# Transformer encoder layer: attention, Hyena convolution by DFT, squared-ReLU MLP

A Trainium2 kernel in Tile, and a series of changes to it. Each change is traced through the code, then its result is given.

The kernel normalises the input, projects q, k, v and the Hyena branch, runs attention, convolves by DFT matmuls, mixes both branches through `w_out`, and applies an MLP whose first product uses seven block products. Most large matmuls split their fp32 operands into `F32R` high and low parts and sum three products in PSUM with `mm3`. Side work is written as generators, such as `filter_taps`, `u_proj` and `att_part`, which the main loops advance step by step. Intermediates pass between phases through DRAM tiles such as `k.taps_d`, `k.h_d` and `k.H_d`. The tile framework orders the engines by tracked reads and writes, and each tag's `bufs` slots and PSUM banks limit how far a loop runs ahead.

## The inputs

The reference program's inputs, by name, type and shape:

~~~text
x: float32 [1, 2048, 1024]
norm1_g: float32 [1, 1024]
w_in: float32 [1, 1024, 2304]
q_norm_g: float32 [1, 64]
k_norm_g: float32 [1, 64]
hy_conv_w: float32 [1, 3, 1536]
hy_conv_b: float32 [1, 1536]
filt_w1: float32 [1, 33, 64]
filt_b1: float32 [1, 64]
filt_w2: float32 [1, 64, 64]
filt_b2: float32 [1, 64]
filt_w3: float32 [1, 64, 64]
filt_b3: float32 [1, 64]
filt_w4: float32 [1, 64, 2048]
filt_freq: float32 [1, 64]
filt_deltas: float32 [1, 2048]
hy_skip_d: float32 [1, 2, 512]
attn_out_g: float32 [1, 512]
hy_out_g: float32 [1, 512]
w_out: float32 [1, 1024, 1024]
norm2_g: float32 [1, 1024]
w_mlp_in: float32 [1, 1024, 4096]
w_mlp_out: float32 [1, 4096, 1024]
final_g: float32 [1024]
~~~

## The kernel

This version passes the check below. Parts that the changes do not touch are left out, as marked.

~~~python
import math
from contextlib import ExitStack
from itertools import chain, islice
import numpy as np
import concourse.bass as bass
import concourse.tile as tile
from concourse import mybir
from concourse.masks import make_identity
F32 = mybir.dt.float32
F32R = mybir.dt.float32r
I32 = mybir.dt.int32
AF = mybir.ActivationFunctionType
ALU = mybir.AluOpType
AX = mybir.AxisListType
PSUM = bass.MemoryType.PSUM
DRAM = bass.MemoryType.DRAM
P = 128
SEQ = 2048
DM = 1024
NT = SEQ // P
ND = DM // P
HD = 64
NQ = 8
NKV = 2
G = NQ // NKV
QW = NQ * HD
HYW = 512
DFF = 4096
EPS = 1e-6
RSQRT_BITS = float(0x5F3759DF)
def f32(ap):
    return ap.bitcast(F32)
class Ctx:
    pass
def setup(tc, ctx, a):
# ... lines 36 to 38 left out
    k.cpool = ctx.enter_context(tc.tile_pool(name="cpool", bufs=1))
    k.dram = ctx.enter_context(tc.tile_pool(name="dram", bufs=1, space=DRAM))
    k.ident = k.cpool.tile([P, P], F32, name="ident")
    make_identity(nc, k.ident)
    k.identr = k.cpool.tile([P, P], F32R, name="identr")
    nc.vector.tensor_copy(out=k.identr[:], in_=k.ident[:])
    k.q_d = k.dram.tile([NQ, P, SEQ], F32, name="q_d")
    k.k_d = k.dram.tile([NKV, 2, P, SEQ], F32, name="k_d")
    k.v_d = k.dram.tile([NT, P, NKV, P], F32, name="v_d")
    k.aT_d = k.dram.tile([2, DM, SEQ], F32, name="aT_d")
    k.att_d = k.dram.tile([SEQ, QW], F32, name="att_d")
    k.tw_d = k.dram.tile([2, 17, P, 2, 3, P], F32, name="tw_d")
    k.h_d = k.dram.tile([SEQ, DM], F32, name="h_d")
    k.taps_d = k.dram.tile([2, HYW, 2 * SEQ], F32, name="taps_d")
    k.nrm_d = k.dram.tile([2, HYW], F32, name="nrm_d")
    k.F_d = k.dram.tile([2, 17, P, 2, HYW], F32, name="F_d")
    k.z_d = [k.dram.tile([HYW, SEQ], F32, name=f"z_d{i}") for i in range(2)]
    k.uw_d = k.dram.tile([3 * HYW // P, P, 2, ND, P], F32, name="uw_d")
    k.h2_d = k.dram.tile([SEQ, DM], F32, name="h2_d")
    k.mo_d = k.dram.tile([7, P, 4, 512], F32, name="mo_d")
    k.H_d = k.dram.tile([2, DFF // 512, 4, P, 2, 2, 2, P], F32, name="H_d")
    k.u_d = k.dram.tile([3 * HYW, SEQ], F32, name="u_d")
    return k
def sbuf(k, name, bufs=1, **kw):
    return k.tc.tile_pool(name=name, bufs=bufs, reuse_waits="tile", **kw)
RS = lambda *a: rstd_from_root(*a)
class Banks:
    def __init__(self, k, name, single, double=()):
# ... lines 67 to 69 left out
        self.cm = k.tc.tile_pool(name=name, bufs=1, space=PSUM, reuse_waits="tile")
    def __enter__(self):
        self.pool = self.cm.__enter__()
        return self
    def __exit__(self, *e):
        return self.cm.__exit__(*e)
    def get(self, tag, name, dtype=F32):
        shape = [P, 2, 512] if tag in self.double else [P, 512]
        return self.pool.tile(shape, dtype, name=name, tag=tag, bufs=self.bufs[tag])
def rstd_of(k, pool, ssq, n, width, name):
    nc = k.nc
    y = pool.tile([P, width], F32, name=name + "y")
    r = pool.tile([P, width], F32, name=name)
    e = pool.tile([P, width], F32, name=name + "e")
# ... lines 84 to 91 left out
def rstd_from_root(k, pool, ssq, n, width, name):
    nc = k.nc
    y = pool.tile([P, width], F32, name=name + "y")
    r = pool.tile([P, width], F32, name=name)
    e = pool.tile([P, width], F32, name=name + "e")
    nc.vector.tensor_scalar(out=y[:], in0=ssq, scalar1=1.0 / n, scalar2=EPS, op0=ALU.mult, op1=ALU.add)
    nc.scalar.activation(out=e[:], in_=y[:], func=AF.Sqrt)
    nc.vector.reciprocal(out=r[:], in_=e[:])
    nc.vector.tensor_mul(out=e[:], in0=r[:], in1=r[:])
    nc.vector.scalar_tensor_tensor(out=e[:], in0=e[:], scalar=-0.5, in1=y[:], op0=ALU.mult, op1=ALU.mult)
    nc.vector.scalar_tensor_tensor(out=r[:], in0=e[:], scalar=1.5, in1=r[:], op0=ALU.add, op1=ALU.mult)
    return r
def spaced(gen, n):
    for i, _ in enumerate(gen):
        yield
        if i % n == n - 1:
            yield
def mixed(a, na, b, nb):
    while True:
        for gen, n, other in ((a, na, b), (b, nb, a)):
            for _ in range(n):
                if next(gen, "done") == "done":
                    yield from other
                    return
                yield
def pump(gen, n=1):
    for _ in range(n):
        if gen is None or next(gen, "done") == "done":
            return
def mm3(k, out, l_hi, l_lo, r_hi, r_lo, start, stop):
    mm = k.nc.tensor.matmul
    mm(out, l_hi, r_hi, start=start, stop=False)
    mm(out, l_hi, r_lo, start=False, stop=False)
    mm(out, l_lo, r_hi, start=False, stop=stop)
XL, FL = 1, 3
def qkv_proj(k, pa, ps, side):
    nc, a = k.nc, k.a
    x, w_in = a["x"][0], a["w_in"][0]
    k.g1 = k.cpool.tile([P, ND], F32, name="g1")
    nc.scalar.dma_start(out=k.g1[:], in_=a["norm1_g"][0].rearrange("(d p) -> p d", p=P),
                        allow_slow_non_contiguous=True)
    qkg = pa.tile([P, 2, HD], F32, name="qkg", bufs=1)
# ... lines 134 to 136 left out
    unit = pa.tile([P, HD], F32, name="unit", bufs=1)
    nc.gpsimd.memset(unit[:], 0.0)
    nc.gpsimd.memset(unit[:, 0:1], 1.0)
    W = QW + 2 * NKV * HD
    wh = pa.tile([P, ND, W], F32R, name="wh", bufs=1)
    wl = pa.tile([P, ND, W], F32R, name="wl", bufs=1)
    def load_w(c0, c1):
        for d in range(ND):
            raw = pa.tile([P, c1 - c0], F32, name=f"wraw{c0}", bufs=2)
            nc.sync.dma_start(out=raw[:], in_=w_in[d * P:(d + 1) * P, c0:c1])
            nc.scalar.mul(out=wh[:, d, c0:c1], in_=raw[:], mul=k.g1[:, d:d + 1])
            nc.vector.scalar_tensor_tensor(out=wl[:, d, c0:c1], in0=raw[:], scalar=k.g1[:, d:d + 1],
                                           in1=f32(wh[:, d, c0:c1]), op0=ALU.mult, op1=ALU.subtract)
    def load_x(t):
        xt = pa.tile([P, DM], F32, name="xt", bufs=2)
        nc.sync.dma_start(out=xt[:], in_=x[t * P:(t + 1) * P, :])
        return xt
    def normed(t, xt):
        xs = pa.tile([P, DM], F32, name="xs", bufs=XL + 1)
        ssq = pa.tile([P, 1], F32, name="ssq")
        nc.scalar.activation(out=xs[:], in_=xt[:], func=AF.Square, accum_out=ssq[:])
        r = RS(k, pa, ssq[:], DM, 1, "rstd")
        nc.scalar.mul(out=xs[:], in_=xt[:], mul=r[:])
        return xs
    def turned(t, xs):
        hi = pa.tile([P, ND, P], F32R, name="ah", bufs=2)
        lo = pa.tile([P, ND, P], F32R, name="al", bufs=2)
# ... lines 164 to 172 left out
        return hi, lo
    def project(hi, lo, c0, cw):
        o = ps.get("qk", "qkv")
        for d in range(ND):
            mm3(k, o[:, :cw], hi[:, d], lo[:, d], wh[:, d, c0:c0 + cw], wl[:, d, c0:c0 + cw], d == 0, d == ND - 1)
        return o
    NH = NQ + NKV
    def taken(t, oq, okv):
        y = pa.tile([P, NH, HD], F32, name="y", bufs=2)
        nc.scalar.copy(out=y[:, :NQ], in_=oq[:].rearrange("p (h e) -> p h e", e=HD))
        nc.scalar.copy(out=y[:, NQ:], in_=okv[:, :P].rearrange("p (h e) -> p h e", e=HD))
        vhl = pa.tile([P, NKV, 2, HD], F32R, name="vhl")
# ... lines 185 to 188 left out
        z = pa.tile([P, NH, HD], F32, name="z", bufs=2)
        nc.scalar.activation(out=z[:, :NQ], in_=oq[:].rearrange("p (h e) -> p h e", e=HD), func=AF.Square)
        nc.scalar.activation(out=z[:, NQ:], in_=okv[:, :P].rearrange("p (h e) -> p h e", e=HD), func=AF.Square)
        cs = pa.tile([P, 2, HD], F32, name="cs", bufs=2)
# ... lines 193 to 196 left out
        w = pa.tile([P, NH, HD], F32, name="w", bufs=2)
        nc.gpsimd.tensor_mul(out=w[:], in0=y[:], in1=cs[:, 0:1].to_broadcast([P, NH, HD]))
        return y, z, w, cs
    def norm_rope(t, y, z, w, cs):
        ss = pa.tile([P, NH], F32, name="ss")
# ... lines 202 to 212 left out
        hl = pa.tile([P, NH, 2, HD], F32R, name="hl", bufs=FL)
# ... lines 214 to 216 left out
    def twice(hl):
        kk = pa.tile([P, NKV, 2, 2, HD], F32R, name="kk", bufs=FL - 1)
# ... lines 219 to 222 left out
    def finish(t, hl, kk, g):
# ... lines 224 to 227 left out
        qs = pa.tile([P, 4, P], F32R, name="qs", bufs=3)
# ... lines 229 to 270 left out
def u_proj(k, pu, ps):
# ... lines 272 to 274 left out
    H, NB = 512, 4
    cw = pu.tile([P, 3, nct], F32, name="cw", bufs=1)
    nc.sync.dma_start(out=cw[:], in_=a["hy_conv_w"][0].rearrange("w (c p) -> p w c", p=P),
                      allow_slow_non_contiguous=True)
    cb = pu.tile([P, nct], F32, name="cb", bufs=1)
    nc.sync.dma_start(out=cb[:], in_=a["hy_conv_b"][0].rearrange("(c p) -> p c", p=P),
                      allow_slow_non_contiguous=True)
    edge = pu.tile([P, nct, 2], F32, name="edge", bufs=1)
    def load_a(b, d):
        t = pu.tile([P, 2, H], F32R, name="aT", bufs=ND)
        nc.sync.dma_start(out=f32(t[:]), in_=k.aT_d[:, d * P:(d + 1) * P, b * H:(b + 1) * H].rearrange("a p t -> p a t"))
        return t
    def load_w(b, ct):
        w = pu.tile([P, 2, ND, P], F32R, name="uw", bufs=2)
        if b:
            nc.sync.dma_start(out=f32(w[:]), in_=k.uw_d[ct])
            return w, iter(())
        c0 = 768 + ct * P
        raw = pu.tile([P, ND, P], F32, name="uraw", bufs=2)
        nc.sync.dma_start(out=raw[:], in_=w_in[:, c0:c0 + P].rearrange("(d p) c -> p d c", p=P))
        def split():
            for d in range(ND):
                nc.scalar.mul(out=w[:, 0, d], in_=raw[:, d], mul=k.g1[:, d:d + 1])
                nc.gpsimd.tensor_mul(out=raw[:, d], in0=raw[:, d], in1=k.g1[:, d:d + 1].to_broadcast([P, P]))
                nc.gpsimd.tensor_sub(out=w[:, 1, d], in0=raw[:, d], in1=f32(w[:, 0, d]))
                yield
            nc.sync.dma_start(out=k.uw_d[ct], in_=f32(w[:]))
            yield
        return w, split()
# ... lines 304 to 307 left out
    for b in range(NB):
        last = b == NB - 1
        for ct in range(nct):
# ... lines 311 to 314 left out
            u = pu.tile([P, H + 3], F32, name="u", bufs=2)
# ... lines 316 to 336 left out
            y = pu.tile([P, H + 1], F32, name="uy", bufs=2)
# ... lines 338 to 344 left out
def load_k(k, pool, kv, b, bufs):
    c = []
    for part in range(2):
        t = pool.tile([P, 512], F32R, name="kt", bufs=bufs)
# ... lines 349 to 351 left out
def load_q(k, n):
    kv, t = n // NT, n % NT
    q = k.early.tile([P, G, P], F32R, name="q", bufs=3)
    q2 = k.early.tile([P, G, P], F32R, name="q2", bufs=3)
# ... lines 356 to 359 left out
def load_v(k, pool, half):
    v = pool.tile([P, NT // 2, NKV, P], F32R, name="vt", bufs=1)
# ... lines 362 to 364 left out
def attention(k, a1, ps, side):
    nc = k.nc
    fold = a1.tile([P, HD], F32, name="fold", bufs=1)
    nc.vector.tensor_copy(out=fold[:HD], in_=k.ident[:HD, :HD])
    nc.vector.tensor_copy(out=fold[HD:], in_=k.ident[HD:, HD:])
    one = a1.tile([P, P], F32, name="one", bufs=1)
    nc.vector.memset(one[:], 1.0)
    ones = a1.tile([P, P], F32R, name="ones", bufs=1)
    nc.vector.tensor_copy(out=ones[:], in_=one[:])
    def peak(u, i):
# ... lines 375 to 377 left out
        if i == 0:
            u.top = a1.tile([P, G, 4], F32, name="top", bufs=2)
        nc.vector.tensor_reduce(out=u.top[:, h, b:b + 1], in_=s[:], axis=AX.X, op=ALU.max, negate=True)
        if i == 15:
            low = a1.tile([P, G], F32, name="low", bufs=2)
            nc.vector.tensor_reduce(out=low[:], in_=u.top[:], axis=AX.X, op=ALU.min)
            u.diag = a1.tile([P, G, P], F32R, name="diag", bufs=2)
# ... lines 385 to 390 left out
    def weights(u, j):
# ... lines 392 to 396 left out
        p = a1.tile([P, 512], F32, name="p", bufs=PB)
        ph = a1.tile([P, 512], F32R, name="ph", bufs=PH)
        pl = a1.tile([P, 512], F32R, name="pl", bufs=PH)
# ... lines 400 to 402 left out
        if j == 0:
            u.p0 = p
            u.sum = a1.tile([P, 512], F32, name="sum", bufs=2)
# ... lines 406 to 408 left out
    def weighted(u, j, ph, pl):
# ... lines 410 to 414 left out
        if j == 15:
            u.os = a1.tile([P, 512], F32, name="os", bufs=2)
            nc.scalar.copy(out=u.os[:], in_=u.o[:])
    def finish(u):
# ... lines 419 to 423 left out
        r = a1.tile([P, G], F32, name="r", bufs=2)
        nc.vector.reciprocal(out=r[:], in_=f[:, 256:256 + G])
        ao = a1.tile([P, G, HD], F32, name="ao", bufs=2)
# ... lines 427 to 473 left out
LAG = 2
AHEAD = 22
SH = 2
PB = 5
PH = 3
RATE = 1.1
MA, MB = 1, 6
START = 0
FIN = 4
NOP = 8
NRAW = 4
def mix_weights(k, pool, part):
    nc, a = k.nc, k.a
    wo, raws = [], []
    for c in range(4):
        r0 = (4 * part + c) * P
        raw = pool.tile([P, DM], F32, name="oraw", tag="raw", bufs=NRAW)
        (nc.scalar if part else nc.sync).dma_start(out=raw[:], in_=a["w_out"][0, r0:r0 + P, :])
        raws.append(raw)
    yield
    for c, raw in enumerate(raws):
        g = k.go[:, 4 * part + c:4 * part + c + 1]
        hi, lo = (k.wa.tile([P, DM], F32R, name="wo", tag="op", bufs=NOP) for _ in range(2))
        nc.scalar.mul(out=hi[:], in_=raw[:], mul=g)
        nc.vector.scalar_tensor_tensor(out=lo[:], in0=raw[:], scalar=g, in1=f32(hi[:]),
                                       op0=ALU.mult, op1=ALU.subtract)
        wo.append((hi, lo))
    yield wo
def mix_setup(k, pool):
    nc, a = k.nc, k.a
    k.go = k.wa.tile([P, 8], F32, name="go")
    nc.scalar.dma_start(out=k.go[:, 0:4], in_=a["attn_out_g"][0].rearrange("(c p) -> p c", p=P),
                        allow_slow_non_contiguous=True)
    nc.scalar.dma_start(out=k.go[:, 4:8], in_=a["hy_out_g"][0].rearrange("(c p) -> p c", p=P),
                        allow_slow_non_contiguous=True)
    k.ones = k.wa.tile([P, 1], F32, name="ones")
    nc.vector.memset(k.ones[:], 1.0)
    *_, k.wo0 = mix_weights(k, pool, 0)
def operand_parts(k, src):
    hi = k.wa.tile([P, 4, P], F32R, name="oh", bufs=2)
    lo = k.wa.tile([P, 4, P], F32R, name="ol", bufs=2)
# ... lines 515 to 517 left out
def att_operands(k, ps, t):
    nc = k.nc
    ax = k.wa.tile([P, QW], F32, name="mx", bufs=2)
    nc.sync.dma_start(out=ax[:], in_=k.att_d[t * P:(t + 1) * P, :])
    sq = k.wa.tile([P, 4, P], F32, name="sq")
    ssq = k.wa.tile([P, 1], F32, name="assq", bufs=2)
# ... lines 524 to 529 left out
def hy_operands(k, ps, t):
    nc = k.nc
    hx = k.wa.tile([P, 4, P], F32, name="mx", bufs=2)
    nc.sync.dma_start(out=hx[:], in_=k.z_d[1][:, t * P:(t + 1) * P].rearrange("(c p) t -> p c t", p=P))
    sq = k.wa.tile([P, 4, P], F32, name="sq")
    nc.scalar.activation(out=sq[:], in_=hx[:], func=AF.Square)
    sp = ps.get("s", "ss")
    for c in range(4):
        nc.tensor.matmul(sp[:, 0:1], sq[:, c], k.ones[:], start=c == 0, stop=c == 3)
    r = rstd_from_root(k, k.wa, sp[:, 0:1], QW, 1, "ar")
    return (*operand_parts(k, hx[:]), r)
def project(k, ps, j, h, wo, hi, lo, r):
    d = ps.get("s", "op")
    js = slice(j * 512, (j + 1) * 512)
    for c in range(4):
        mm3(k, d[:], hi[:, c], lo[:, c], wo[c][0][:, js], wo[c][1][:, js], c == 0, c == 3)
        yield
    k.nc.vector.scalar_tensor_tensor(out=h, in0=d[:], scalar=r[:], in1=h, op0=ALU.mult, op1=ALU.add)
def att_part(k, pool, ps, ts):
    nc, x = k.nc, k.a["x"][0]
    ops = att_operands(k, ps, ts[0])
    for i, t in enumerate(ts):
        nxt = att_operands(k, ps, ts[i + 1]) if i + 1 < len(ts) else None
        for j in range(2):
            at = slice(t * P, (t + 1) * P), slice(j * 512, (j + 1) * 512)
            h = pool.tile([P, 512], F32, name="h", bufs=3)
            nc.sync.dma_start(out=h[:], in_=x[at])
            yield from project(k, ps, j, h[:], k.wo0, *ops)
            nc.sync.dma_start(out=k.h_d[at], in_=h[:])
        ops = nxt
CYCLE = (5, 1), (1, 0), (2, 0), (3, 1), (6, 0), (4, 1), (7, 0)
USES = 1, 2, 6, 7, 5, 3, 4
def products(n):
    return [(i - back, p) for i in range(n + 1) for p, back in CYCLE if 0 <= i - back < n]
# ... lines 564 to 568 left out
def right_sums(engine, t1, t2, t3, b11, b12, b22):
    engine.tensor_sub(out=t1, in0=b12, in1=b11)
    engine.tensor_sub(out=t2, in0=b22, in1=t1)
    engine.tensor_sub(out=t3, in0=b22, in1=b12)
M_SLOT = {1: 0, 2: 1, 3: 3, 4: 6, 5: 4, 6: 5, 7: 2}
def mix(k, mo, pool, ps, side, mlp):
    nc, a = k.nc, k.a
    g2 = pool.tile([P, ND], F32, name="g2", bufs=1)
    nc.scalar.dma_start(out=g2[:], in_=a["norm2_g"][0].rearrange("(d p) -> p d", p=P), allow_slow_non_contiguous=True)
    k.mh, k.ml = ([mo.tile([P, 4, 512], F32R, name=f"m{part}{i}", bufs=1) for i in range(7)] for part in "hl")
    order = [(half, i, s) for half in range(2) for i in range(4) for s in range(2)]
    tiles = [8 * half + 4 * s + i for half, i, s in order]
    weights = mix_weights(k, mo, 1)
    next(weights)
    pump(side, 10 ** 6)
    hx = hy_operands(k, ps, tiles[0])
    wo = next(weights)
    def normed(h):
        m = mo.tile([P, DM], F32, name="m", tag="raw", bufs=NRAW)
        ssq = pool.tile([P, 1], F32, name="r2s", bufs=2)
        nc.scalar.activation(out=m[:], in_=h[:], func=AF.Square, accum_out=ssq[:])
        r2 = rstd_from_root(k, pool, ssq[:], DM, 1, "r2")
        nc.vector.tensor_scalar_mul(out=m[:], in0=h[:], scalar1=r2[:])
        return m
    def turn(half, i, s, m):
        if s == 0:
            k.sa = pool.tile([P, 2, 4, P], F32, name="sa", bufs=2)
        else:
            k.sb = pool.tile([P, 5, 4, P], F32, name="sb", bufs=1)
        b = k.sb if s else k.sa
        for c in range(2):
            tp = ps.get("s", "mt")
            for d in range(4):
                nc.tensor.transpose(tp[:, d * P:(d + 1) * P], m[:, (4 * c + d) * P:(4 * c + d + 1) * P], k.ident[:])
            for d in range(4):
                nc.scalar.mul(out=b[:, c, d], in_=tp[:, d * P:(d + 1) * P], mul=g2[:, 4 * c + d:4 * c + d + 1])
        if s:
            sa, sb = k.sa, k.sb
            engine = nc.gpsimd if half and i == 3 else nc.vector
            right_sums(engine, sb[:, 2], sb[:, 3], sb[:, 0], sa[:, 0], sb[:, 0], sb[:, 1])
            engine.tensor_sub(out=sb[:, 4], in0=sa[:, 1], in1=sb[:, 3])
            return half, slice(i * P, (i + 1) * P), [sa[:, 0], sa[:, 1]] + [sb[:, j] for j in range(5)]
    def keep(half, cs, ops):
        for j, x in enumerate(ops):
            if half:
                nc.sync.dma_start(out=k.mo_d[j, :, :, cs], in_=x)
                continue
            nc.scalar.copy(out=k.mh[j][:, :, cs], in_=x)
            (nc.gpsimd if j in MIX_POOL else nc.vector).tensor_sub(out=k.ml[j][:, :, cs], in0=x,
                                                                   in1=f32(k.mh[j][:, :, cs]))
    late, done = [], None
    for n, t in enumerate(tiles):
        h = pool.tile([P, DM], F32, name="h", bufs=2)
# ... lines 622 to 640 left out
ML = 1
MIX_POOL = 4, 5, 6
LEAD = 5
def mlp_in(k, mo, ps):
    nc, a = k.nc, k.a
    NB = 2 * DFF // 256
    raws, sums, ops, blk = {}, {}, {}, {}
    k.mi = None
    def load(n):
        raws[n] = []
        for i in range(2):
            raw = mo.tile([P, ND, P], F32, name="w1raw", tag="raw", bufs=NRAW)
            f0 = n % (NB // 2) * 256 + i * P
            nc.sync.dma_start(out=raw[:], in_=a["w_mlp_in"][0, :, f0:f0 + P].rearrange("(d p) f -> p d f", p=P))
            raws[n].append(raw)
    def prepare(n, p):
        if p == 1:
# ... lines 658 to 661 left out
        if p == 6:
            t = [k.mi.tile([P, 4, P], F32, name=f"ws{i}", bufs=1 + (i == 3))[:] for i in range(4)]
            q = sums[n][0]
            left_sums(nc.gpsimd if n else nc.vector, *t, q["11"], q["12"], q["21"], q["22"])
            sums[n].update({3: t[3], 5: t[0], 6: t[1], 7: t[2]})
        op = k.wa.tile([P, 2, 4, P], F32R, name="wop", tag="op", bufs=NOP)
        nc.scalar.copy(out=op[:, 0], in_=sums[n][p])
        nc.vector.tensor_sub(out=op[:, 1], in0=sums[n][p], in1=f32(op[:, 0]))
        ops[n, p] = op
        if p == 4 and n + 2 < NB:
            load(n + 2)
    def right(p):
        j = M_SLOT[p]
        nc.sync.dma_start(out=f32(k.ml[j][:]), in_=k.mo_d[j])
        nc.scalar.copy(out=k.mh[j][:], in_=f32(k.ml[j][:]))
        nc.vector.tensor_sub(out=k.ml[j][:], in0=f32(k.ml[j][:]), in1=f32(k.mh[j][:]))
    def tile(name, bufs):
        return k.mi.tile([P, 512], F32, name=name, bufs=bufs)
    def add(x, u, name="r", bufs=4):
        t = tile(name, bufs)
        nc.vector.tensor_add(out=t[:], in0=x, in1=u[:])
        return t
    def keep(n, r, s, t):
        if r == s:
            nc.vector.scalar_tensor_tensor(out=t[:], in0=t[:], scalar=0.0, in1=t[:], op0=ALU.max, op1=ALU.mult)
        else:
            nc.scalar.activation(out=t[:], in_=t[:], func=AF.Relu)
            nc.gpsimd.tensor_mul(out=t[:], in0=t[:], in1=t[:])
        half, f = n // (NB // 2), n % (NB // 2)
        nc.sync.dma_start(out=k.H_d[half, f // 2, :, :, f % 2, s, r].rearrange("t p e -> p t e"),
                          in_=t[:].rearrange("p (t e) -> p t e", e=P))
    def bank(p):
        return ps.get("x", "g")[:, 0] if p in (7, 3) else ps.get("s", "g")[:]
    def product(n, p):
        op, j, g = ops.pop((n, p)), M_SLOT[p], bank(p)
        for c in range(4):
            mm3(k, g, op[:, 0, c], op[:, 1, c], k.mh[j][:, c], k.ml[j][:, c], c == 0, c == 3)
        return g
    load(0)
    yield
    seq = products(NB)
    early = []
    for x in seq[:2]:
        prepare(*x)
        early.append(product(*x))
    yield
    for x in seq[2:LEAD]:
        prepare(*x)
    for i, (n, p) in enumerate(seq):
# ... lines 711 to 715 left out
        if n == NB // 2 - 1:
            right(p)
        if p == 1:
            b.p1 = tile("sn", 2)
            nc.scalar.copy(out=b.p1[:], in_=g)
        elif p == 2:
            keep(n, 0, 0, add(g, b.p1))
        elif p == 6:
            b.u2 = add(g, b.p1, "u2", 1)
        elif p == 7:
            b.g7 = g
            b.v = add(g, b.u2)
        elif p == 5:
            b.u4 = add(g, b.u2, "u4", 1)
            keep(n, 1, 1, add(b.g7, b.u4))
        elif p == 3:
            keep(n, 0, 1, add(g, b.u4))
        elif p == 4:
            nc.vector.tensor_add(out=b.v[:], in0=g, in1=b.v[:])
            keep(n, 1, 0, b.v)
NQD = DFF // 512
def mlp_out(k, pool, ps):
    nc, a = k.nc, k.a
    NB = 2 * NQD * 4
    hops, wops, wraw, sts, hs = {}, {}, {}, {}, {}
    def load_h(n):
        st = sts[n] = pool.tile([P, 2, 2, 2, P], F32, name="hst", bufs=3)
        half, q, i = n // (NQD * 4), n // 4 % NQD, n % 4
        (nc.sync if n else nc.scalar).dma_start(out=st[:].rearrange("p c g k e -> p (c g k e)"),
                          in_=k.H_d[half, q, i].rearrange("p c g k e -> p (c g k e)"))
    def split_h(n):
        st = sts.pop(n)
        hi = pool.tile([P, 2, 2, 2, P], F32R, name="hh", bufs=4)
        if n == 0:
            final_tiles()
        lo = pool.tile([P, 2, 2, 2, P], F32R, name="hl", bufs=4)
        hops[n] = hi, lo
        nc.scalar.copy(out=hi[:], in_=st[:])
        nc.vector.tensor_sub(out=lo[:], in0=st[:], in1=f32(hi[:]))
    outs = []
    def final_tiles():
        k.gf = pool.tile([P, DM], F32, name="gf", bufs=1)
        outs.append(pool.tile([P, DM], F32, name="o", bufs=2))
    def load_w(q, c):
        wraw[q, c] = raw = pool.tile([P, 2, DM], F32, name="w2raw", bufs=2)
        f0 = q % NQD * 512 + 256 * c
        src = a["w_mlp_out"][0, f0:f0 + 256].rearrange("(k p) n -> p k n", p=P)
        if q:
            nc.sync.dma_start(out=raw[:], in_=src)
        else:
            for e in range(2):
                (nc.sync if c else nc.scalar).dma_start(out=raw[:, e], in_=src[:, e])
    def split_w(q, c):
        raw = wraw.pop((q, c))
        wops[q, c] = w = pool.tile([P, 2, 2, DM], F32R, name="w2", bufs=4)
        if q:
            nc.scalar.copy(out=w[:, 0], in_=raw[:])
            nc.gpsimd.tensor_sub(out=w[:, 1], in0=raw[:], in1=f32(w[:, 0]))
        else:
            for e in range(2):
                nc.scalar.copy(out=w[:, 0, e], in_=raw[:, e])
                nc.vector.tensor_sub(out=w[:, 1, e], in0=raw[:, e], in1=f32(w[:, 0, e]))
    def load_hs(half, t):
        r0 = (8 * half + t) * P
        nc.sync.dma_start(out=hs[half, t][:], in_=k.h2_d[r0:r0 + P, :])
    def residual(half, t):
        hs[half, t] = pool.tile([P, DM], F32, name="hs", bufs=8)
    def final(half, t):
        h = hs.pop((half, t))
        o = outs.pop() if outs else pool.tile([P, DM], F32, name="o", bufs=2)
        ssq = pool.tile([P, 1], F32, name="fs", bufs=2)
        nc.scalar.activation(out=o[:], in_=h[:], func=AF.Square, accum_out=ssq[:])
        r = rstd_from_root(k, pool, ssq[:], DM, 1, "rf")
        nc.vector.scalar_tensor_tensor(out=o[:], in0=h[:], scalar=r[:], in1=k.gf[:], op0=ALU.mult, op1=ALU.mult)
        r0 = (8 * half + t) * P
        nc.sync.dma_start(out=a["out"][0, r0:r0 + P, :], in_=o[:])
    order = [4 * g + i for i in range(4) for g in range(2)]
    for t in order:
        residual(0, t)
# ... lines 795 to 801 left out
    for t in order[:2]:
        load_hs(0, t)
    nc.scalar.dma_start(out=k.gf[:], in_=a["final_g"].unsqueeze(0).to_broadcast([P, DM]))
    for n in range(NB):
# ... lines 806 to 815 left out
        for t in order[2 * n + 2:2 * n + 4]:
            load_hs(0, t)
        hi, lo = hops.pop(n)
        for g in range(2):
            h = hs[half, 4 * g + i]
            d = ps.get("x", "y")
            for j in range(2):
                js = slice(512 * j, 512 * (j + 1))
                for c in range(2):
                    w = wops[q, c]
                    for e in range(2):
                        mm3(k, d[:, j], hi[:, c, g, e], lo[:, c, g, e], w[:, 0, e, js], w[:, 1, e, js],
                            c + e == 0, c + e == 2)
            nc.vector.tensor_add(out=h[:], in0=d[:].rearrange("p a b -> p (a b)"), in1=h[:])
            if q % NQD == NQD - 1:
                final(half, 4 * g + i)
                if half == 0:
                    residual(1, 4 * g + i)
                    load_hs(1, 4 * g + i)
MAGIC = 1.5 * 2.0 ** 23
TWO_PI = (6.28125, 0.0019353071795864769)
PI_IN = 3.1415925
def sin_argument(k, pool, ps, bias, freq):
    nc = k.nc
    x = pool.tile([P, 512], F32, name="sx", bufs=6)
    n = pool.tile([P, 512], F32, name="sn", bufs=2)
    nc.vector.tensor_scalar(out=x[:], in0=ps, scalar1=bias, scalar2=freq, op0=ALU.add, op1=ALU.mult)
    nc.vector.tensor_scalar(out=n[:], in0=x[:], scalar1=1.0 / (2.0 * math.pi), scalar2=MAGIC,
                            op0=ALU.mult, op1=ALU.add)
    nc.vector.tensor_scalar(out=n[:], in0=n[:], scalar1=MAGIC, scalar2=None, op0=ALU.subtract)
    for c in TWO_PI:
        nc.vector.scalar_tensor_tensor(out=x[:], in0=n[:], scalar=-c, in1=x[:], op0=ALU.mult, op1=ALU.add)
    nc.vector.tensor_scalar(out=x[:], in0=x[:], scalar1=PI_IN, scalar2=-PI_IN, op0=ALU.min, op1=ALU.max)
    return x
FH = 64
def filter_hidden(k, f1, ps):
    nc, a = k.nc, k.a
    H = FH
    w1 = f1.tile([66, P], F32, name="w1")
    w2 = f1.tile([P, P], F32, name="w2")
    w3 = f1.tile([P, 2, P], F32, name="w3")
    fb = f1.tile([P, 3], F32, name="fb")
    fr = f1.tile([P, 1], F32, name="fr")
    for t in (w1, w2, w3):
        nc.gpsimd.memset(t[:], 0.0)
    for i in range(2):
        h = slice(i * H, (i + 1) * H)
        nc.scalar.dma_start(out=w1[33 * i:33 * (i + 1), h], in_=a["filt_w1"][0])
        nc.scalar.dma_start(out=w2[h, h], in_=a["filt_w2"][0])
        for j in range(2):
            nc.scalar.dma_start(out=w3[h, i, j * H:(j + 1) * H], in_=a["filt_w3"][0])
        for j, b in enumerate(("filt_b1", "filt_b2", "filt_b3")):
            nc.scalar.dma_start(out=fb[h, j:j + 1], in_=a[b][0].unsqueeze(1))
        nc.scalar.dma_start(out=fr[h], in_=a["filt_freq"][0].unsqueeze(1))
    yield
    def sines(args):
        for x in args:
            nc.scalar.activation(out=x[:], in_=x[:], func=AF.Sin)
        return args
    def argument(lhsT, rhs, bias):
        o = ps.get("fl", "fo")
        nc.tensor.matmul(o[:], lhsT, rhs, start=True, stop=True)
        return sin_argument(k, f1, o[:], bias, fr[:])
    args = []
    for b in range(4):
        z = f1.tile([66, 512], F32, name="z", bufs=2)
        nc.scalar.dma_start(out=z[:], in_=a["zT"][:, b * 512:(b + 1) * 512])
        args.append(argument(w1[:], z[:], fb[:, 0:1]))
        yield
    hid = sines(args)
    args = []
    for b in range(4):
        args.append(argument(w2[:], hid[b][:], fb[:, 1:2]))
        yield
    hid = sines(args)
    for b0 in range(0, 4, 2):
        args = []
        for b in (b0, b0 + 1):
            for i in range(2):
                args.append(argument(w3[:, i], hid[b][:], fb[:, 2:3]))
                yield
        for n, h3 in enumerate(sines(args)):
            b, i = b0 + n // 2, n % 2
            s = slice(b * 512, (b + 1) * 512)
            nc.scalar.copy(out=k.hc[:, i, s], in_=h3[:])
            nc.vector.tensor_sub(out=k.hc[H:, i, s], in0=h3[H:], in1=f32(k.hc[H:, i, s]))
def filter_taps(k, f1, ps):
    nc, a = k.nc, k.a
    w4h = f1.tile([P, 4, HYW], F32R, name="w4h")
    w4l = f1.tile([P, 4, HYW], F32R, name="w4l")
    for c in range(4):
        w4 = f1.tile([P, HYW], F32, name="w4", tag="taps", bufs=3)
        for i in range(2):
            nc.scalar.dma_start(out=w4[i * FH:(i + 1) * FH], in_=a["filt_w4"][0, :, c * HYW:(c + 1) * HYW])
        nc.scalar.copy(out=w4h[:, c], in_=w4[:])
        nc.vector.tensor_sub(out=w4l[:, c], in0=w4[:], in1=f32(w4h[:, c]))
    dl = f1.tile([P, 16], F32, name="dl")
    nc.sync.dma_start(out=dl[:], in_=a["filt_deltas"][0].rearrange("(c p) -> p c", p=P),
                      allow_slow_non_contiguous=True)
    dn = f1.tile([P, 16], F32, name="dn")
    nc.vector.tensor_scalar_mul(out=dn[:], in0=dl[:], scalar1=-1.0)
    nc.vector.tensor_tensor(out=dn[:], in0=dn[:], in1=dl[:], op=ALU.min)
    ab = f1.tile([P, 2, 4, 8], F32, name="ab")
    for b in range(4):
        s = slice(b * 512, (b + 1) * 512)
        for i in range(2):
            tr = f1.tile([P, 512], F32, name="tr", bufs=2)
            nc.sync.dma_start(out=tr[:], in_=a["trow"][i:i + 1, s].to_broadcast([P, 512]))
            for o in range(2):
                for ct in range(4):
                    ci = o * 8 + i * 4 + ct
                    cs = slice(ct * P, (ct + 1) * P)
                    ex = f1.tile([P, 512], F32, name="ex", bufs=2)
                    nc.scalar.activation(out=ex[:], in_=tr[:], func=AF.Exp, scale=dn[:, ci:ci + 1])
                    d = ps.get("u", "ft")
                    for part, w in enumerate((w4h, w4l)):
                        nc.tensor.matmul(d[:], w[:, o * 2 + i, cs], k.hc[:, i, s], start=part == 0, stop=part == 1)
                    tp = f1.tile([P, 512], F32, name="taps", bufs=3)
                    nc.vector.tensor_mul(out=tp[:], in0=d[:], in1=ex[:])
                    if i == 1 and b == 0:
                        nc.vector.memset(tp[:, 0:1], 0.0)
                    nc.sync.dma_start(out=k.taps_d[o, cs, i * SEQ + b * 512:i * SEQ + (b + 1) * 512], in_=tp[:])
                    nc.scalar.activation(out=ex[:], in_=tp[:], func=AF.Abs,
                                         accum_out=ab[:, o, ct, 4 * i + b:4 * i + b + 1])
                    yield
    nrm = f1.tile([P, 8], F32, name="nrm")
    nc.vector.tensor_reduce(out=nrm[:], in_=ab[:].rearrange("p o c b -> p (o c) b"), axis=AX.X, op=ALU.add)
    nc.vector.reciprocal(out=nrm[:], in_=nrm[:])
    nc.sync.dma_start(out=k.nrm_d[:].rearrange("o (c p) -> p (o c)", p=P), in_=nrm[:],
                      allow_slow_non_contiguous=True)
RE, IM, NI = 0, 1, 2
AB, XB, TB = 2, 4, 2
def dft_weights(k, pool, k1, half, split):
    nc = k.nc
    t = pool.tile([P, 2, 3, P], F32R, name=f"tw{half}", bufs=TB)
# ... lines 951 to 953 left out
    raw = pool.tile([P, 3, P], F32, name=f"traw{half}", bufs=2)
# ... lines 955 to 959 left out
def accum(k, out, terms):
    n = len(terms)
    for i, (t, m, r_hi, r_lo) in enumerate(terms):
        mm3(k, out, t[:, 0, m], t[:, 1, m], r_hi, r_lo, i == 0, i == n - 1)
def by_freq(ap):
    return ap.rearrange("p g (f c) -> p f g c", c=4)
def freq_split(k, pool, A, j, engine):
    nc = k.nc
    src = by_freq(A)[:, 2 * j:2 * j + 2]
    hi = pool.tile([P, 2, HYW], F32R, name="ah", bufs=AB)
    lo = pool.tile([P, 2, HYW], F32R, name="al", bufs=AB)
    h4 = hi[:].rearrange("p f (g c) -> p f g c", c=4)
    nc.scalar.copy(out=h4, in_=src)
    engine.tensor_sub(out=lo[:].rearrange("p f (g c) -> p f g c", c=4), in0=src, in1=f32(h4))
    return hi, lo
def fwd_dft(k, pool, ps, split, j, new):
    hi, lo = split
    res = []
    if j == 0:
        for i, k1 in enumerate((0, 16)):
            t = dft_weights(k, pool, k1, 0, new)
            d = ps.get("x", "X")
            for ri in range(2):
                accum(k, d[:, ri], [(t, ri, hi[:, i], lo[:, i])])
            res.append((k1, d))
    else:
        t = dft_weights(k, pool, j, 0, new)
        d = ps.get("x", "X")
        re = (hi[:, 0], lo[:, 0])
        im = (hi[:, 1], lo[:, 1])
        accum(k, d[:, 0], [(t, RE, *re), (t, NI, *im)])
        accum(k, d[:, 1], [(t, IM, *re), (t, RE, *im)])
        res.append((j, d))
    return res
def filter_dft(k, g1, ps, side):
    nc, a = k.nc, k.a
    dt = g1.tile([P, P], F32, name="dt")
    nc.scalar.dma_start(out=dt[:], in_=a["dft_taps"])
    A = g1.tile([P, P, P], F32, name="A")[:]
    for o in range(2):
        sc = g1.tile([P, 2, HYW], F32, name="sc", bufs=2)
        nc.scalar.dma_start(out=sc[:, 0], in_=k.nrm_d[o:o + 1].to_broadcast([P, HYW]))
        nc.scalar.dma_start(out=sc[:, 1], in_=a["hy_skip_d"][0, o:o + 1].to_broadcast([P, HYW]))
        tv = k.taps_d[o].rearrange("c t -> (c t)").rearrange("(g p m) -> p g m", p=P, m=P)
        for gb in range(32):
            x = g1.tile([P, 4, P], F32, name="tx", bufs=8)
            nc.sync.dma_start(out=x[:], in_=tv[:, 4 * gb:4 * gb + 4])
            s = ps.get("s", "fs")
            for g in range(4):
                nc.tensor.matmul(s[:, g * P:(g + 1) * P], x[:, g], dt[:], start=True, stop=True)
            h = A[:, 4 * gb:4 * gb + 4].rearrange("p g m -> p (g m)")
            if gb % 2:
                nc.scalar.copy(out=h, in_=s[:])
            else:
                nc.vector.tensor_copy(out=h, in_=s[:])
        nxt = freq_split(k, g1, A, 0, nc.gpsimd)
        for j in range(16):
            cur = nxt
            if j < 15:
                nxt = freq_split(k, g1, A, j + 1, nc.gpsimd)
            pump(side, 1)
            for k1, d in fwd_dft(k, g1, ps, cur, j, o == 0):
                f = g1.tile([P, 2, HYW], F32, name="F", bufs=3)
                nc.vector.tensor_mul(out=f[:], in0=d[:], in1=sc[:, 0:1].to_broadcast([P, 2, HYW]))
                nc.vector.tensor_add(out=f[:, 0], in0=f[:, 0], in1=sc[:, 1])
                nc.sync.dma_start(out=k.F_d[o, k1], in_=f[:])
PUMP_J = 4, 1, 3, 8, 0
def conv(k, o, c1, ps, side):
    nc, a = k.nc, k.a
    if o == 0:
        k.dd = c1.tile([P, 2 * P], F32, name="dd")
        nc.scalar.dma_start(out=k.dd[:], in_=a["dft_data"])
        d4 = c1.tile([P, 2, P], F32, name="d4")
        nc.scalar.dma_start(out=d4[:], in_=a["idft"])
        k.d4h = c1.tile([P, 2, P], F32R, name="d4h")
        k.d4l = c1.tile([P, 2, P], F32R, name="d4l")
        nc.vector.tensor_copy(out=k.d4h[:], in_=d4[:])
        nc.vector.tensor_sub(out=k.d4l[:], in0=d4[:], in1=f32(k.d4h[:]))
    def blocks(ap):
        return ap.rearrange("c t -> (c t)").rearrange("(g p m) -> p g m", p=P, m=P)
    pump(side, PUMP_J[3])
    src = blocks(k.u_d[0:HYW] if o == 0 else k.z_d[0])
    gate = blocks(k.u_d[(o + 1) * HYW:(o + 2) * HYW])
    dst = blocks(k.z_d[o])
    A = c1.tile([P, P, P], F32, name="A")[:]
    Af = by_freq(A)
    for gb in range(16):
        x = c1.tile([P, 4, P], F32, name="x", bufs=XB)
# ... lines 1048 to 1058 left out
    def product(k1, d):
        F = c1.tile([P, 2, HYW], F32, name="F", bufs=2)
        nc.sync.dma_start(out=F[:], in_=k.F_d[o, k1])
        t1 = c1.tile([P, 2, HYW], F32, name="t1", bufs=2)
        t2 = c1.tile([P, 2, HYW], F32, name="t2", bufs=1)
        nc.vector.tensor_mul(out=t1[:], in0=d[:], in1=F[:])
        for ri in range(2):
            nc.vector.tensor_mul(out=t2[:, ri], in0=d[:, ri], in1=F[:, 1 - ri])
        nc.gpsimd.tensor_sub(out=t1[:, 0], in0=t1[:, 0], in1=t1[:, 1])
        nc.gpsimd.tensor_add(out=t1[:, 1], in0=t2[:, 0], in1=t2[:, 1])
        yh = c1.tile([P, 2, HYW], F32R, name="yh", bufs=3)
        yl = c1.tile([P, 2, HYW], F32R, name="yl", bufs=3)
        nc.scalar.copy(out=yh[:], in_=t1[:])
        nc.vector.tensor_sub(out=yl[:], in0=t1[:], in1=f32(yh[:]))
        return yh, yl
    def put(f, s):
        nc.scalar.copy(out=Af[:, f], in_=s[:].rearrange("p (g c) -> p g c", c=4))
# ... lines 1076 to 1104 left out
    def turned(gb):
        r = []
        bh = c1.tile([P, 2, 512], F32R, name="bh", tag="ah", bufs=AB)
        bl = c1.tile([P, 2, 512], F32R, name="bl", tag="al", bufs=AB)
# ... lines 1109 to 1117 left out
    for gb in range(16):
# ... lines 1119 to 1122 left out
        gx = c1.tile([P, 4, P], F32, name="gx", tag="x", bufs=XB)
# ... lines 1124 to 1129 left out
def filter_positions():
    p = np.arange(SEQ)
    q = (SEQ - p) % SEQ
    return p, q
# ... lines 1134 to 1143 left out
def packed(n1, k1ri):
    k1, im = (k1ri // 2, k1ri % 2) if k1ri > 1 else (16 * k1ri, 0)
    return 2.0 * np.pi * ((n1 * k1) % 32) / 32.0, im, k1
# ... lines 1147 to 1173 left out
def rope_table():
    row = np.repeat(np.arange(SEQ // 64, dtype=np.float32), 64)
    col = np.tile(np.arange(64, dtype=np.float32), SEQ // 64)
# ... lines 1177 to 1180 left out
    for i, pos in enumerate((row, col)):
        ang = (pos[:, None] * inv[None, :]).astype(np.float32)
        c, s = np.cos(ang), np.sin(ang)
        o = 32 * i
# ... lines 1185 to 1189 left out
def constants():
    z, t = filter_features()
    taps, data, idft, tw = dft_tables()
    return {"rope": rope_table(), "zT": z, "trow": t, "dft_taps": taps, "dft_data": data, "idft": idft, "twid": tw}
INPUTS = ["x", "norm1_g", "w_in", "q_norm_g", "k_norm_g", "hy_conv_w", "hy_conv_b", "filt_w1", "filt_b1",
          "filt_w2", "filt_b2", "filt_w3", "filt_b3", "filt_w4", "filt_freq", "filt_deltas", "hy_skip_d",
          "attn_out_g", "hy_out_g", "w_out", "norm2_g", "w_mlp_in", "w_mlp_out", "final_g"]
def encoder_layer(tc, a):
    with ExitStack() as ctx:
        k = setup(tc, ctx, a)
        with sbuf(k, "hid") as hid, sbuf(k, "early") as k.early:
            k.hc = hid.tile([P, 2, SEQ], F32R, name="hc")
            with sbuf(k, "p1", 2) as p1, sbuf(k, "f1") as f1:
                with Banks(k, "ps1", {"tp": 2, "qk": 3, "tq": 2, "fl": 1}) as ps:
                    qkv_proj(k, p1, ps, filter_hidden(k, f1, ps))
            with sbuf(k, "at") as at, sbuf(k, "up") as up, sbuf(k, "ft") as ft:
                with Banks(k, "ps2", {"st": 2, "sc": 3, "o": 1, "u": 2}) as ps:
                    taps = filter_taps(k, ft, ps)
                    attention(k, at, ps, chain(islice(spaced(taps, 1), 16), mixed(taps, MA, u_proj(k, up, ps), MB)))
        with sbuf(k, "wa") as k.wa:
            with sbuf(k, "hp") as hp, Banks(k, "ps3", {"s": 4}, {"x": 2}) as ps:
                side = att_part(k, hp, ps, list(range(NT)))
                with sbuf(k, "fd") as fd:
                    mix_setup(k, fd)
                    filter_dft(k, fd, ps, side)
                with sbuf(k, "cv") as cv:
                    conv(k, 0, cv, ps, side)
                    conv(k, 1, cv, ps, side)
                with sbuf(k, "mo") as mo:
                    mlp = mlp_in(k, mo, ps)
                    with sbuf(k, "mx") as mx:
                        mix(k, mo, mx, ps, side, mlp)
                    with sbuf(k, "mi") as k.mi:
                        pump(mlp)
        with sbuf(k, "out") as out, Banks(k, "ps5", {}, {"x": 4}) as ps:
            mlp_out(k, out, ps)
def kernel(**inputs):
    import concourse.bacc as bacc
    from concourse.bass_utils import run_bass_kernel_spmd
    nc = bacc.Bacc("TRN2", target_bir_lowering=False, num_devices=1)
    arrays, a = {}, {}
    given = {n: np.ascontiguousarray(inputs[n]) for n in INPUTS}
    given.update(constants())
    for name, v in given.items():
        arrays[f"in_{name}"] = v
        a[name] = nc.dram_tensor(f"in_{name}", v.shape, mybir.dt.from_np(v.dtype), kind="ExternalInput").ap()
    a["out"] = nc.dram_tensor("out", (1, SEQ, DM), F32, kind="ExternalOutput").ap()
    with tile.TileContext(nc) as tc:
        encoder_layer(tc, a)
    r = run_bass_kernel_spmd(nc, [arrays], core_ids=[0])
    return r.results[0]["out"]
~~~

## The check

Each version is built for the chip and then run in the instruction-level simulator with its race detector on. The run must end, and the outputs must be finite and agree with the reference within bounds. A version can fail by a data race (a PSUM bank conflict among them), a semaphore race, a deadlock, NaN or inf, wrong values, a read of memory that it has not written, or a refusal by the build. The simulator fills memory that was never written with NaN and refuses most reads of bytes that still belong to an earlier tile. Tile gives a tile its slot at its first write; tiles of one tag take their slots in the order in which the code first writes them, while other ready work may be reordered; a deadlock over slots is found when the kernel is built.

## Change 1, to the kernel above

~~~diff
--- before.py
+++ after.py
@@ -991,22 +991,31 @@
         accum(k, d[:, 1], [(t, IM, *re), (t, RE, *im)])
         res.append((j, d))
     return res
+def tap_blocks(k, o, gb):
+    tv = k.taps_d[o].rearrange("c t -> (c t)").rearrange("(g p m) -> p g m", p=P, m=P)
+    x = k.tx.tile([P, 4, P], F32, name="tx", bufs=8)
+    k.nc.sync.dma_start(out=x[:], in_=tv[:, 4 * gb:4 * gb + 4])
+    return x
+def taps_ahead(k, ps):
+    with sbuf(k, "ft", side="right") as ft:
+        yield from filter_taps(k, ft, ps)
+    k.txp = sbuf(k, "tx", side="right")
+    k.tx = k.txp.__enter__()
+    k.dt = k.tx.tile([P, P], F32, name="dt")
+    k.nc.sync.dma_start(out=k.dt[:], in_=k.a["dft_taps"])
+    k.x0 = [tap_blocks(k, 0, gb) for gb in range(8)]
 def filter_dft(k, g1, ps, side):
     nc, a = k.nc, k.a
-    dt = g1.tile([P, P], F32, name="dt")
-    nc.scalar.dma_start(out=dt[:], in_=a["dft_taps"])
     A = g1.tile([P, P, P], F32, name="A")[:]
     for o in range(2):
         sc = g1.tile([P, 2, HYW], F32, name="sc", bufs=2)
         nc.scalar.dma_start(out=sc[:, 0], in_=k.nrm_d[o:o + 1].to_broadcast([P, HYW]))
         nc.scalar.dma_start(out=sc[:, 1], in_=a["hy_skip_d"][0, o:o + 1].to_broadcast([P, HYW]))
-        tv = k.taps_d[o].rearrange("c t -> (c t)").rearrange("(g p m) -> p g m", p=P, m=P)
         for gb in range(32):
-            x = g1.tile([P, 4, P], F32, name="tx", bufs=8)
-            nc.sync.dma_start(out=x[:], in_=tv[:, 4 * gb:4 * gb + 4])
+            x = k.x0.pop(0) if k.x0 else tap_blocks(k, o, gb)
             s = ps.get("s", "fs")
             for g in range(4):
-                nc.tensor.matmul(s[:, g * P:(g + 1) * P], x[:, g], dt[:], start=True, stop=True)
+                nc.tensor.matmul(s[:, g * P:(g + 1) * P], x[:, g], k.dt[:], start=True, stop=True)
             h = A[:, 4 * gb:4 * gb + 4].rearrange("p g m -> p (g m)")
             if gb % 2:
                 nc.scalar.copy(out=h, in_=s[:])
@@ -1202,9 +1211,9 @@
             with sbuf(k, "p1", 2) as p1, sbuf(k, "f1") as f1:
                 with Banks(k, "ps1", {"tp": 2, "qk": 3, "tq": 2, "fl": 1}) as ps:
                     qkv_proj(k, p1, ps, filter_hidden(k, f1, ps))
-            with sbuf(k, "at") as at, sbuf(k, "up") as up, sbuf(k, "ft") as ft:
+            with sbuf(k, "at") as at, sbuf(k, "up") as up:
                 with Banks(k, "ps2", {"st": 2, "sc": 3, "o": 1, "u": 2}) as ps:
-                    taps = filter_taps(k, ft, ps)
+                    taps = taps_ahead(k, ps)
                     attention(k, at, ps, chain(islice(spaced(taps, 1), 16), mixed(taps, MA, u_proj(k, up, ps), MB)))
         with sbuf(k, "wa") as k.wa:
             with sbuf(k, "hp") as hp, Banks(k, "ps3", {"s": 4}, {"x": 2}) as ps:
@@ -1212,6 +1221,7 @@
                 with sbuf(k, "fd") as fd:
                     mix_setup(k, fd)
                     filter_dft(k, fd, ps, side)
+                k.txp.__exit__(None, None, None)
                 with sbuf(k, "cv") as cv:
                     conv(k, 0, cv, ps, side)
                     conv(k, 1, cv, ps, side)
~~~

The change runs `filter_taps` from a new generator `taps_ahead`, which keeps `ft` in a right-side pool, then opens a right-side `tx` pool and loads `k.dt` and eight tap blocks before `filter_dft`. Two things are to be checked: whether `taps_ahead` runs to its end inside `attention`, so that `k.x0` holds completed taps, and whether `tx` nests properly and fits beside the pools open until its manual exit.

`filter_taps` yields 2·2·4·4 = 64 times and writes `k.nrm_d` only after the last yield. `filter_dft` already needs `k.nrm_d`, so the chain given to `attention` has to drive the generator past that point. `yield from` adds no yield, so the same closing `next` leaves `ft`, opens `tx` and fills `k.x0`. All 64 stores to `k.taps_d` are traced by then, and the eight loads depend on those that write the rows they read.

`ft` and `tx` are the only printed right-side pools and open one after the other, so closing `at`, `up`, `early` and `hid` does not cross them. `tx` takes 8·2 KiB plus 512 B for `k.dt`. `ft` needed about 30 KiB there, and in `filter_dft` the same 16.5 KiB have left `fd`. The manual exit follows the last reader and precedes `cv`.

`k.x0.pop(0)` hands out blocks 0 to 7 in load order. Block 8 waits for the slot of block 0, whose four matmuls are traced earlier, and the eight slots rotate onward through `o == 1`.

Verdict: it passes the check.

Result: the version passed the check.

## Change 2, to the kernel above

~~~diff
--- before.py
+++ after.py
@@ -739,59 +739,37 @@
     NB = 2 * NQD * 4
     hops, wops, wraw, sts, hs = {}, {}, {}, {}, {}
     def load_h(n):
-        st = sts[n] = pool.tile([P, 2, 2, 2, P], F32, name="hst", bufs=3)
+        st = sts[n] = pool.tile([P, 2, 2, 2, P], F32, name="hst", bufs=2)
         half, q, i = n // (NQD * 4), n // 4 % NQD, n % 4
-        (nc.sync if n else nc.scalar).dma_start(out=st[:].rearrange("p c g k e -> p (c g k e)"),
+        nc.sync.dma_start(out=st[:].rearrange("p c g k e -> p (c g k e)"),
                           in_=k.H_d[half, q, i].rearrange("p c g k e -> p (c g k e)"))
     def split_h(n):
         st = sts.pop(n)
-        hi = pool.tile([P, 2, 2, 2, P], F32R, name="hh", bufs=4)
-        if n == 0:
-            final_tiles()
-        lo = pool.tile([P, 2, 2, 2, P], F32R, name="hl", bufs=4)
-        hops[n] = hi, lo
+        hops[n] = hi, lo = [pool.tile([P, 2, 2, 2, P], F32R, name="hh" + part, bufs=4) for part in "hl"]
         nc.scalar.copy(out=hi[:], in_=st[:])
         nc.vector.tensor_sub(out=lo[:], in0=st[:], in1=f32(hi[:]))
-    outs = []
-    def final_tiles():
-        k.gf = pool.tile([P, DM], F32, name="gf", bufs=1)
-        outs.append(pool.tile([P, DM], F32, name="o", bufs=2))
     def load_w(q, c):
         wraw[q, c] = raw = pool.tile([P, 2, DM], F32, name="w2raw", bufs=2)
         f0 = q % NQD * 512 + 256 * c
-        src = a["w_mlp_out"][0, f0:f0 + 256].rearrange("(k p) n -> p k n", p=P)
-        if q:
-            nc.sync.dma_start(out=raw[:], in_=src)
-        else:
-            for e in range(2):
-                (nc.sync if c else nc.scalar).dma_start(out=raw[:, e], in_=src[:, e])
+        nc.sync.dma_start(out=raw[:], in_=a["w_mlp_out"][0, f0:f0 + 256].rearrange("(k p) n -> p k n", p=P))
     def split_w(q, c):
         raw = wraw.pop((q, c))
-        wops[q, c] = w = pool.tile([P, 2, 2, DM], F32R, name="w2", bufs=4)
-        if q:
-            nc.scalar.copy(out=w[:, 0], in_=raw[:])
-            nc.gpsimd.tensor_sub(out=w[:, 1], in0=raw[:], in1=f32(w[:, 0]))
-        else:
-            for e in range(2):
-                nc.scalar.copy(out=w[:, 0, e], in_=raw[:, e])
-                nc.vector.tensor_sub(out=w[:, 1, e], in0=raw[:, e], in1=f32(w[:, 0, e]))
+        wops[q, c] = hi, lo = [pool.tile([P, 2, DM], F32R, name="w2" + part, bufs=4) for part in "hl"]
+        nc.scalar.copy(out=hi[:], in_=raw[:])
+        nc.gpsimd.tensor_sub(out=lo[:], in0=raw[:], in1=f32(hi[:]))
     def load_hs(half, t):
+        h = hs[half, t] = pool.tile([P, DM], F32, name="hs", bufs=10)
         r0 = (8 * half + t) * P
-        nc.sync.dma_start(out=hs[half, t][:], in_=k.h2_d[r0:r0 + P, :])
-    def residual(half, t):
-        hs[half, t] = pool.tile([P, DM], F32, name="hs", bufs=8)
+        nc.sync.dma_start(out=h[:], in_=k.h2_d[r0:r0 + P, :])
     def final(half, t):
         h = hs.pop((half, t))
-        o = outs.pop() if outs else pool.tile([P, DM], F32, name="o", bufs=2)
+        o = pool.tile([P, DM], F32, name="o", bufs=2)
         ssq = pool.tile([P, 1], F32, name="fs", bufs=2)
         nc.scalar.activation(out=o[:], in_=h[:], func=AF.Square, accum_out=ssq[:])
         r = rstd_from_root(k, pool, ssq[:], DM, 1, "rf")
-        nc.vector.scalar_tensor_tensor(out=o[:], in0=h[:], scalar=r[:], in1=k.gf[:], op0=ALU.mult, op1=ALU.mult)
+        nc.vector.scalar_tensor_tensor(out=o[:], in0=h[:], scalar=r[:], in1=gf[:], op0=ALU.mult, op1=ALU.mult)
         r0 = (8 * half + t) * P
         nc.sync.dma_start(out=a["out"][0, r0:r0 + P, :], in_=o[:])
-    order = [4 * g + i for i in range(4) for g in range(2)]
-    for t in order:
-        residual(0, t)
     load_h(0)
     load_w(0, 0)
     load_w(0, 1)
@@ -799,9 +777,11 @@
     split_h(0)
     split_w(0, 0)
     split_w(0, 1)
-    for t in order[:2]:
+    order = [4 * g + i for i in range(4) for g in range(2)]
+    for t in order:
         load_hs(0, t)
-    nc.scalar.dma_start(out=k.gf[:], in_=a["final_g"].unsqueeze(0).to_broadcast([P, DM]))
+    gf = pool.tile([P, DM], F32, name="gf", bufs=1)
+    nc.scalar.dma_start(out=gf[:], in_=a["final_g"].unsqueeze(0).to_broadcast([P, DM]))
     for n in range(NB):
         half, q, i = n // (NQD * 4), n // 4, n % 4
         if n + 2 < NB:
@@ -813,8 +793,6 @@
                 load_w(q + 1, i)
             else:
                 split_w(q + 1, i - 2)
-        for t in order[2 * n + 2:2 * n + 4]:
-            load_hs(0, t)
         hi, lo = hops.pop(n)
         for g in range(2):
             h = hs[half, 4 * g + i]
@@ -822,15 +800,14 @@
             for j in range(2):
                 js = slice(512 * j, 512 * (j + 1))
                 for c in range(2):
-                    w = wops[q, c]
+                    wh, wl = wops[q, c]
                     for e in range(2):
-                        mm3(k, d[:, j], hi[:, c, g, e], lo[:, c, g, e], w[:, 0, e, js], w[:, 1, e, js],
+                        mm3(k, d[:, j], hi[:, c, g, e], lo[:, c, g, e], wh[:, e, js], wl[:, e, js],
                             c + e == 0, c + e == 2)
             nc.vector.tensor_add(out=h[:], in0=d[:].rearrange("p a b -> p (a b)"), in1=h[:])
             if q % NQD == NQD - 1:
                 final(half, 4 * g + i)
                 if half == 0:
-                    residual(1, 4 * g + i)
                     load_hs(1, 4 * g + i)
 MAGIC = 1.5 * 2.0 ** 23
 TWO_PI = (6.28125, 0.0019353071795864769)
~~~

The change rewrites `mlp_out` so that `load_hs` allocates and loads each `hs` tile, all eight first-half tiles are loaded up front, `w2` is split into two tags, and `hst` has two buffers. Two things are to be checked: whether each `hs` tile is loaded exactly once before its `tensor_add` and fits ten slots, and whether two `hst` slots suffice for the order of `load_h` and `split_h`.

`order` is [0, 4, 1, 5, 2, 6, 3, 7], so the new loop allocates and loads each of the eight first-half tiles once, all [P, DM] of it, before any `tensor_add` reads `h`. At n = 28 + i, `final` pops `(0, 4 * g + i)` before `load_hs(1, 4 * g + i)` allocates its successor, first read at n = 32 + i. Eight tiles are live at most, against ten slots.

An `hst` tile is read only by its own `split_h`. That call waits for the tile's DMA and for slots of `hhh` and `hhl`, four each, freed by the matmuls of block n - 4. A third `hst` tile therefore waits on a split that waits on nothing later, and two slots close no circle.

`w2h` and `w2l` are separate tags with four slots each, enough for two `c` at `q` and `q + 1`. The large tiles take 8 + 32 + 16 + 64 + 40 + 8 + 4 = 172 KiB, below the roughly 208 KiB usable per partition that the Trainium skill's page "SBUF — State Buffer" states.

Verdict: it passes the check.

Result: the version passed the check.

## Change 3, on top of change 2

~~~diff
--- before.py
+++ after.py
@@ -571,7 +571,7 @@
     engine.tensor_sub(out=t2, in0=b22, in1=t1)
     engine.tensor_sub(out=t3, in0=b22, in1=b12)
 M_SLOT = {1: 0, 2: 1, 3: 3, 4: 6, 5: 4, 6: 5, 7: 2}
-def mix(k, mo, pool, ps, side, mlp):
+def mix(k, mo, pool, ps, mlp):
     nc, a = k.nc, k.a
     g2 = pool.tile([P, ND], F32, name="g2", bufs=1)
     nc.scalar.dma_start(out=g2[:], in_=a["norm2_g"][0].rearrange("(d p) -> p d", p=P), allow_slow_non_contiguous=True)
@@ -580,7 +580,6 @@
     tiles = [8 * half + 4 * s + i for half, i, s in order]
     weights = mix_weights(k, mo, 1)
     next(weights)
-    pump(side, 10 ** 6)
     hx = hy_operands(k, ps, tiles[0])
     wo = next(weights)
     def normed(h):
@@ -677,9 +676,9 @@
         nc.vector.tensor_sub(out=k.ml[j][:], in0=f32(k.ml[j][:]), in1=f32(k.mh[j][:]))
     def tile(name, bufs):
         return k.mi.tile([P, 512], F32, name=name, bufs=bufs)
-    def add(x, u, name="r", bufs=4):
+    def add(x, u, name="r", bufs=5):
         t = tile(name, bufs)
-        nc.vector.tensor_add(out=t[:], in0=x, in1=u[:])
+        nc.vector.tensor_add(out=t[:], in0=x[:], in1=u[:])
         return t
     def keep(n, r, s, t):
         if r == s:
@@ -690,12 +689,10 @@
         half, f = n // (NB // 2), n % (NB // 2)
         nc.sync.dma_start(out=k.H_d[half, f // 2, :, :, f % 2, s, r].rearrange("t p e -> p t e"),
                           in_=t[:].rearrange("p (t e) -> p t e", e=P))
-    def bank(p):
-        return ps.get("x", "g")[:, 0] if p in (7, 3) else ps.get("s", "g")[:]
     def product(n, p):
-        op, j, g = ops.pop((n, p)), M_SLOT[p], bank(p)
+        op, j, g = ops.pop((n, p)), M_SLOT[p], ps.get("s", "g")
         for c in range(4):
-            mm3(k, g, op[:, 0, c], op[:, 1, c], k.mh[j][:, c], k.ml[j][:, c], c == 0, c == 3)
+            mm3(k, g[:], op[:, 0, c], op[:, 1, c], k.mh[j][:, c], k.ml[j][:, c], c == 0, c == 3)
         return g
     load(0)
     yield
@@ -717,21 +714,21 @@
             right(p)
         if p == 1:
             b.p1 = tile("sn", 2)
-            nc.scalar.copy(out=b.p1[:], in_=g)
+            nc.scalar.copy(out=b.p1[:], in_=g[:])
         elif p == 2:
             keep(n, 0, 0, add(g, b.p1))
         elif p == 6:
-            b.u2 = add(g, b.p1, "u2", 1)
+            b.u2 = add(g, b.p1, "u2", 2)
         elif p == 7:
             b.g7 = g
             b.v = add(g, b.u2)
         elif p == 5:
-            b.u4 = add(g, b.u2, "u4", 1)
+            b.u4 = add(g, b.u2, "u4", 2)
             keep(n, 1, 1, add(b.g7, b.u4))
         elif p == 3:
             keep(n, 0, 1, add(g, b.u4))
         elif p == 4:
-            nc.vector.tensor_add(out=b.v[:], in0=g, in1=b.v[:])
+            nc.vector.tensor_add(out=b.v[:], in0=g[:], in1=b.v[:])
             keep(n, 1, 0, b.v)
 NQD = DFF // 512
 def mlp_out(k, pool, ps):
@@ -1192,12 +1189,13 @@
                 with sbuf(k, "cv") as cv:
                     conv(k, 0, cv, ps, side)
                     conv(k, 1, cv, ps, side)
-                with sbuf(k, "mo") as mo:
-                    mlp = mlp_in(k, mo, ps)
-                    with sbuf(k, "mx") as mx:
-                        mix(k, mo, mx, ps, side, mlp)
-                    with sbuf(k, "mi") as k.mi:
-                        pump(mlp)
+                pump(side, 10 ** 6)
+            with sbuf(k, "mo") as mo, Banks(k, "ps4", {"s": 8}) as ps:
+                mlp = mlp_in(k, mo, ps)
+                with sbuf(k, "mx") as mx:
+                    mix(k, mo, mx, ps, mlp)
+                with sbuf(k, "mi") as k.mi:
+                    pump(mlp)
         with sbuf(k, "out") as out, Banks(k, "ps5", {}, {"x": 4}) as ps:
             mlp_out(k, out, ps)
 def kernel(**inputs):
~~~

The change drains `side` before `hp` closes, gives `mix` and `mlp_in` a new `ps4` of eight `s` banks, and adds buffers to `r`, `u2` and `u4`. Two things are to be checked: whether every bank taken under `ps4`, including `b.g7` and the early products, is released before its slot is needed again, and whether `wa`, `mo` and `mi` fit SBUF together.

`ps3` holds 4 single and 2 double tiles, eight banks, and closes before `ps4` takes its eight. The early products are `seq[:2]`, (0, 1) and (0, 2). The version it starts from drew both from an `s` tag of four. Now they leave six banks for the `mt` tiles traced after them, each read by the instructions that follow it. In the main loop every step reads its own `g`; only `b.g7` outlives its step. `CYCLE` ends with `(7, 0)` and begins with `(5, 1)`, so (n, 5) comes directly after (n, 7), and `add(b.g7, b.u4)` frees that bank. Two banks are live there, and none waits on a later product.

`pump(side, 10 ** 6)` runs with `hp` and `ps3` open. It traces the last reads of `k.wo0`, which holds all eight `op` slots, before `mix_weights(k, mo, 1)` asks for eight.

`hp` held three 2 KiB `h` tiles and is closed when `mo` opens. `mi` gains one 2 KiB tile each of `r`, `u2` and `u4`. The 6 KiB cancel, so the sum is unchanged.

Verdict: it passes the check.

Result: the version passed the check.

## Change 4, to the kernel above

~~~diff
--- before.py
+++ after.py
@@ -813,8 +813,6 @@
                 load_w(q + 1, i)
             else:
                 split_w(q + 1, i - 2)
-        for t in order[2 * n + 2:2 * n + 4]:
-            load_hs(0, t)
         hi, lo = hops.pop(n)
         for g in range(2):
             h = hs[half, 4 * g + i]
~~~

The change removes from the `n` loop of `mlp_out` the two lines that call `load_hs(0, t)` for `order[2 * n + 2:2 * n + 4]`. Two things are to be checked: whether the eight `hs` slots still pass from first-half tiles to those of `residual(1, 4 * g + i)` in order, and whether every first-half `hs` tile receives its `k.h2_d` rows before `tensor_add` reads it.

`residual(0, t)` only calls `pool.tile`; it writes nothing. A tile takes its slot at its first write, so the `hs` slots are taken in the order of first writes. On the second-half side, `final(half, 4 * g + i)` finishes with a first-half tile before `load_hs(1, 4 * g + i)` writes its successor. Eight tiles share eight slots in that order, and no wait runs in a circle.

`order` is [0, 4, 1, 5, 2, 6, 3, 7]. The surviving `for t in order[:2]:` loads t = 0 and t = 4, which serve n = 0. The deleted loop was the only caller of `load_hs(0, t)` for 1, 5, 2, 6, 3 and 7.

At n = 1, g = 0, `h = hs[half, 4 * g + i]` is tile 1. Its first write is `nc.vector.tensor_add(out=h[:], ..., in1=h[:])`, which also reads it. `out` opens after `wa` closes and reuses its space, where the `op` tag held `wop` tiles. The read meets bytes that still belong to such an earlier tile, and the simulator refuses it. Without that refusal the add would take stale bytes in place of the residual.

Verdict: it reads memory that it has not written, or goes out of bounds.

Result: the version read memory that it had not written, or went out of bounds.

~~~text
RuntimeError: Attempt to read data for sbuf tensor hs_25687 (id: 4342) accessed memory that's potentially conflicting with
  - wop_25471 (line 667, 
~~~
